# A change to a kernel

A Trainium2 kernel in raw Bass. Each change is traced through the code before it is run; then its result is given, and at the end why.

## The inputs

From the reference program:

~~~python
D_MODEL = 1024
BATCH = 1
SEQ = 256
DEPTH = 1
N_META = 16
N_HEADS = 16
N_KV_HEADS = 4
HEAD_DIM = 64
Q_PER_KV = N_HEADS // N_KV_HEADS
Q_DIM = N_HEADS * HEAD_DIM
KV_DIM = N_KV_HEADS * HEAD_DIM
WINDOW = 128
ATT_BLOCK = 128
N_BUCKETS = 32
MAX_DISTANCE = 128
SSM_EXPAND = 2
D_INNER = SSM_EXPAND * D_MODEL
SSM_HEAD_DIM = 64
N_SSM_HEADS = D_INNER // SSM_HEAD_DIM
N_GROUPS = 4
HEADS_PER_GROUP = N_SSM_HEADS // N_GROUPS
D_STATE = 128
CONV_WIDTH = 4
CONV_DIM = D_INNER + 2 * N_GROUPS * D_STATE
CHUNK = 128
DT_MIN = 0.001
DT_MAX = 0.1
N_EXPERTS = 32
TOP_K = 4
D_FF = D_MODEL
SWIGLU_ALPHA = 1.702
SWIGLU_LIMIT = 7.0
MOE_BLOCK = 256
N_BRANCHES = 2
EPS = 1e-5
IN_SIZES = (Q_DIM, KV_DIM, KV_DIM, D_INNER, CONV_DIM, N_SSM_HEADS, N_BRANCHES * D_MODEL)
IN_DIM = sum(IN_SIZES)
kernel_name = "hybrid_swa_ssd_moe_block"
_drawn_inputs = setup_inputs
def setup_inputs(seed: int = 0) -> dict:
    key = jax.random.key(seed)
    ks = jax.random.split(key, 24)
    def nrm(k, shape, scale):
        return jax.random.normal(k, shape, jnp.float32) * scale
    def gain(k, shape):
        return 1.0 + nrm(k, shape, 0.02)
    dt0 = jnp.exp(jax.random.uniform(ks[8], (DEPTH, N_SSM_HEADS), jnp.float32)
                  * (math.log(DT_MAX) - math.log(DT_MIN)) + math.log(DT_MIN))
    return {
        "x": nrm(ks[0], (BATCH, SEQ, D_MODEL), 1.0),
        "meta_tokens": nrm(ks[1], (N_META, D_MODEL), 1.0),
        "rel_bias": nrm(ks[2], (N_BUCKETS, N_HEADS), 0.5),
        "norm_mix_g": gain(ks[3], (DEPTH, D_MODEL)),
        "w_in": nrm(ks[4], (DEPTH, D_MODEL, IN_DIM), D_MODEL ** -0.5),
        "attn_sinks": nrm(ks[5], (DEPTH, N_HEADS), 0.5),
        "conv_w": nrm(ks[6], (DEPTH, CONV_WIDTH, CONV_DIM), CONV_WIDTH ** -0.5),
        "conv_b": nrm(ks[7], (DEPTH, CONV_DIM), 0.01),
        "dt_bias": dt0 + jnp.log(-jnp.expm1(-dt0)),
        "a_log": jnp.log(jax.random.uniform(ks[9], (DEPTH, N_SSM_HEADS), jnp.float32, 1.0, 16.0)),
        "d_skip": gain(ks[10], (DEPTH, N_SSM_HEADS)),
        "ssm_norm_g": gain(ks[11], (DEPTH, D_INNER)),
        "w_attn_br": nrm(ks[12], (DEPTH, Q_DIM, D_MODEL), Q_DIM ** -0.5),
        "w_ssm_br": nrm(ks[13], (DEPTH, D_INNER, D_MODEL), D_INNER ** -0.5),
        "w_out": nrm(ks[14], (DEPTH, D_MODEL, D_MODEL), D_MODEL ** -0.5),
        "norm_ffn_g": gain(ks[15], (DEPTH, D_MODEL)),
        "w_router": nrm(ks[16], (DEPTH, D_MODEL, N_EXPERTS), D_MODEL ** -0.5),
        "b_router": nrm(ks[17], (DEPTH, N_EXPERTS), 0.01),
        "w_exp_in": nrm(ks[18], (DEPTH, N_EXPERTS, D_MODEL, 2 * D_FF), D_MODEL ** -0.5),
        "b_exp_in": nrm(ks[19], (DEPTH, N_EXPERTS, 2 * D_FF), 0.01),
        "w_exp_out": nrm(ks[20], (DEPTH, N_EXPERTS, D_FF, D_MODEL), D_FF ** -0.5),
        "b_exp_out": nrm(ks[21], (DEPTH, N_EXPERTS, D_MODEL), 0.01),
        "norm_final_g": gain(ks[22], (D_MODEL,)),
    }
def setup_inputs(seed=0):
    import zlib
    import numpy as np
    out = dict(_drawn_inputs(seed))
    spreads = {}
    factors = {'attn_sinks': 8.0, 'b_exp_in': 8.0, 'b_exp_out': 8.0, 'norm_final_g': 2.83}
    for name, (base, spread) in spreads.items():
        noise = np.random.default_rng([zlib.crc32(name.encode()), seed]).standard_normal(out[name].shape)
        drawn = base * np.exp(spread * noise) if base else spread * noise
        out[name] = jnp.asarray(drawn.astype(out[name].dtype))
    for name, factor in factors.items():
        out[name] = (out[name] * factor).astype(out[name].dtype)
    return out
~~~

## The kernel

This version passes the check below. Parts that the changes do not touch are left out, as marked.

~~~python
import math
from contextlib import ExitStack
import numpy as np
import concourse.bass as bass
from concourse import mybir
F32 = mybir.dt.float32
BF16 = mybir.dt.bfloat16
U32 = mybir.dt.uint32
I32 = mybir.dt.int32
ALU = mybir.AluOpType
ACT = mybir.ActivationFunctionType
AX = mybir.AxisListType.X
P = 128
D = 1024
KT = D // P
META = 16
SEQ = 256
NT = META + SEQ
BLK = 128
# ... lines 20 to 30 left out
PASSES = SEQ // CAP
# ... lines 32 to 46 left out
LK = NT + META + BLK
def distance_one_hots():
    x = np.arange(VL)
    dist = NT - 1 - x
# ... lines 51 to 60 left out
class Chain:
    def __init__(self, eng, sem, base=0):
        self.eng, self.sem, self.base, self.n = eng, sem, base, 0
    def link(self, ins):
        self.n += 1
        ins.then_inc(self.sem, 1)
        self.eng.wait_ge(self.sem, self.base + self.n)
def hybrid_layer(nc, x, meta, rel, g_mix, w_in, sinks, conv_w, conv_b, dt_bias, a_log, d_skip, g_ssm,
                 w_att, w_ssm, w_out, g_ffn, w_rt, b_rt, w1, b1, w2, b2, g_fin, c_sq, c_oh, out):
    ctx = ExitStack()
    with ctx:
        def sb(name, shape, dt=F32):
            return ctx.enter_context(nc.sbuf_tensor(name, shape, dt))
        def sem(name):
            return ctx.enter_context(nc.semaphore(name))
        ring = sb("ring", [P, SLOTS, SLOT])
        squares = sb("squares", [P, 5, P])
        ident, tri_le, tri_gt, ones, iota2 = (squares[:, i, :] for i in range(5))
        wdt = sb("wdt", [P, KT, SH])
        wrt = sb("wrt", [P, KT, E])
# ... lines 81 to 83 left out
        col_gmix, col_gffn, col_gssm = cols[:, 120:128], cols[:, 128:136], cols[:, 136:152]
# ... lines 85 to 105 left out
        uT = at(0, KT, NT)
        yaT = at(2176, KT, SEQ)
        bT, cT = at(4224, G, NT), at(5312, G, NT)
        xTC = at(6400, 2, DI)
        bTC = at(10496, 2, G * NS)
        R = 11520
        qT = at(R, KT, SEQ)
        kT = at(R + 2048, KV // 2, NT)
        vTC = at(R + 3136, 3, KV * HD)
        toep = at(R + 3904, HEADS, LK)
        xin = at(R + 3904, 3, D)
        vT, dtT = at(6400, 2, NT), at(6400 + 2 * NT, NT)
        cumT = at(6400, 2, BLK)
# ... lines 119 to 128 left out
        xpre, cv, sg = spare_at(0, 2, 276), spare_at(552, 2, NT), spare_at(1096, 2, NT)
        xs = spare_at(1640, 3, NT)
        xm, xdec0 = [spare[:, 2456:2968], at(S0 + 5888, 512)], spare[:, 2968:3480]
        ztmp = spare_at(2 * SLOT, 2, 512)
        cumbc = at(S0, 2, HPG, BLK)
        em_tiles = [spare[:, 5120:6144].rearrange("p (h l) -> p h l", h=HPG), at(S0 + 2048, HPG, BLK)]
        early = [em_tiles[0], at(8448, HPG, BLK)]
# ... lines 136 to 140 left out
        yT = at(S0, 16, SEQ)
        mT = at(0, KT, SEQ)
# ... lines 143 to 147 left out
        u2T = at(R + 12288, KT, P)
# ... lines 149 to 153 left out
        glu, sig = at(4736, 2, 256), at(4224, 2, 256)
        s2 = wdt[:, :, :].rearrange("p k h -> p (k h)")
        gwt = rows[:, :, :]
        router_words = dts[:, :, :].rearrange("p a b -> p (a b)")
        lg, mk, left, off, expl = (router_words[:, 64 * i:64 * i + 64].rearrange("p (c e) -> p c e", c=2) for i in range(5))
        gsel0 = router_words[:, 320:448].rearrange("p (c n) -> p c n", c=2)
        usel = at(R + 12288, KT, CAP)
# ... lines 161 to 167 stand in the diff
        wtok = at(SM + 176, 2, 40)
        ident3 = at(SM + 256, 40)
        ofl = at(SM + 296, 8)
        maskb = at(SM + 304, 2, E, dt=BF16)
        tri_lt_b, ones_b = at(SM + 336, P, dt=BF16), at(SM + 400, P, dt=BF16)
        topv, negm, wsum = at(SM + 464, 2, 8), at(SM + 480, 2, 1), at(SM + 484, 2, 1)
        def ring_run(j):
            return ring[:, 4 * j:4 * j + 4, :].rearrange("p s w -> p (s w)")
        places = [at(6400, 2 * BUF), at(6400 + 2 * BUF, 2 * BUF), ring_run(2), ring_run(1), ring_run(0)]
# ... lines 177 to 182 stand in the diff
        slot_used = sem("slot_used")
        first_part = [sem(f"first_part{i}") for i in range(2 * PLACES)]
        last_part, last_quarter = [sem(f"last_part{i}") for i in range(8)], sem("last_quarter")
# ... lines 186 to 193 stand in the diff
        zeros_set, sq_done, ssq_ready, rstd_ready, un_ready, acc_final, tail_chain = (sem(n) for n in (
            "zeros_set", "sq_done", "ssq_ready", "rstd_ready", "un_ready", "acc_final", "tail_chain"))
        tile_ready, tile_saved = sem("tile_ready"), sem("tile_saved")
        rows_T, cols_saved, tab_ready, avec_ready, avec_saved = (sem(n) for n in (
            "rows_T", "cols_saved", "tab_ready", "avec_ready", "avec_saved"))
        cumT_saved, cum_out, fall_ready, cumbc_in = sem("cumT_saved"), sem("cum_out"), sem("fall_ready"), [sem(f"cumbc_in{i}") for i in range(2)]
        a_ready, cum_ready, decay_ready, alog_exp, nabs_ready, dt_exp = (sem(n) for n in (
            "a_ready", "cum_ready", "decay_ready", "alog_exp", "nabs_ready", "dt_exp"))
        qk_ready, logit_done, max_ready, exp_ready, p_ready, pt_ready, ptm_saved, ptb_saved, pv_ready, ya_saved = (
            sem(n) for n in ("qk_ready", "logit_done", "max_ready", "exp_ready", "p_ready", "pt_ready",
                             "ptm_saved", "ptb_saved", "pv_ready", "ya_saved"))
        conv_ready, csig_ready, xs_ready, tr_ready, tr_saved, xdec0_ready, st0_ready, st0_saved, z_ready, z_saved = (
            sem(n) for n in ("conv_ready", "csig_ready", "xs_ready", "tr_ready", "tr_saved", "xdec0_ready",
                             "st0_ready", "st0_saved", "z_ready", "z_saved"))
        cb_ready, e_ready, m_ready, y_ready, y_done, yn_ready = (sem(n) for n in (
            "cb_ready", "e_ready", "m_ready", "y_ready", "y_done", "yn_ready"))
        y_read, xdt_ready = sem("y_read"), sem("xdt_ready")
        gate_ready, gate_saved, branch_used, gsig_ready, m_done, h_ready, h_done = (sem(n) for n in (
            "gate_ready", "gate_saved", "branch_used", "gsig_ready", "m_done", "h_ready", "h_done"))
        u2_ready, u2_saved, u2_last_saved, lg_ready, b2_cleared, topexp_in, topexp_ready, mask_ready, rank_ready, u_ready = (
            sem(n) for n in ("u2_ready", "u2_saved", "u2_last_saved", "lg_ready", "b2_cleared", "topexp_in", "topexp_ready",
                             "mask_ready", "rank_ready", "u_ready"))
        wo_half, gat_part, usel_part = sem("wo_half"), sem("gat_part"), sem("usel_part")
        b1_ready, flag_ready, hid_ready = sem("b1_ready"), sem("flag_ready"), sem("hid_ready")
        g_ready, gat_ready, s2_ready, s2_saved, usel_ready, glu_ready, esig_ready, hs_ready, hT_ready, hT_saved = (
            sem(n) for n in ("g_ready", "gat_ready", "s2_ready", "s2_saved", "usel_ready", "glu_ready",
                             "esig_ready", "hs_ready", "hT_ready", "hT_saved"))
        b_ready, gw_ready, ye_saved, last_sc_ready, fin_ready = (sem(n) for n in (
            "b_ready", "gw_ready", "ye_saved", "last_sc_ready", "fin_ready"))
        def cols_of(w, c0, kt=KT, k0=0, n=256):
# ... lines 224 to 232 left out
        K8 = (lambda s: slot_view(s, KT, 256))
# ... lines 234 to 242 left out
        def att_branch_chunk(dp):
            parts = []
            for half in range(2):
                for j in range(2):
                    parts.append((lambda s, half=half, j=j: slot_view(s, KT, 256)[64 * half:64 * half + 64, 4 * j:4 * j + 4, :],
# ... lines 248 to 258 left out
        loaded_at, seen, before, held = [], [0] * SLOTS, [], [None] * SLOTS
        for n, parts in enumerate(chunks):
# ... lines 261 to 266 left out
        T_K, T_V = 0, 2
# ... lines 268 to 273 left out
        def conv_cols(i):
            return SEQ + 4 if 4 <= i < 8 else NT
# ... lines 276 to 278 left out
        def branch_done(dp):
            return branch_order.index((dp, 2)) + 1
# ... lines 281 to 285 left out
        for i, n in enumerate(cx):
            released[n] = (tile_ready, T_X + 2 * i + 2)
        for i, pair in enumerate(cz):
            for n in pair:
                released[n] = (z_ready, 2 * i + 2)
        for dp in range(4):
            for n in cg[dp]:
                released[n] = (gate_ready, 2 * dp + 2)
            for bi, n in enumerate((ca[dp], *cs[dp])):
                released[n] = (branch_used, branch_order.index((dp, bi)) + 1)
# ... lines 296 to 298 left out
        def cum_of(it):
            return bass.AP(cum_rows.tensor, it * HPG * BLK, [[0, P], [1, HPG * BLK]])
# ... lines 301 to 325 left out
        def _(sp):
            sp.dma_start(xin[0:META, 0, :], meta).then_inc(x_in[0], 16)
            for c in range(2):
                sp.dma_start(xin[:, c + 1, :], x[c * P:(c + 1) * P, :]).then_inc(x_in[c + 1], 16)
# ... lines 330 to 335 left out
            for n, parts in enumerate(chunks):
# ... lines 337 to 411 left out
        def _(pool):
# ... lines 413 to 424 left out
            pool.wait_ge(last_ssq, 1)
            pool.tensor_tensor(rstd[:, 2:3], ssq[:, 2:3], half_neg[:, 2:3], ALU.pow).then_inc(last_rstd, 1)
            for dst, src, n in ((dtb, dt_bias, SH), (alog, a_log, SH), (dskip, d_skip, SH), (brt, b_rt, E),
                                (sink_nat, sinks, HEADS)):
                pool.dma_start(dst[:, :], bass.AP(src.tensor, 0, [[0, P], [1, n]])).then_inc(vec_in, 16)
            pool.dma_start(wdt[:, :, :], cols_of(w_in, COL_DT, n=SH)).then_inc(vec_in, 16)
            pool.dma_start(wrt[:, :, :].rearrange("p (s k) e -> p s k e", k=4), w_rt.rearrange("(s p k) e -> p s k e", p=P, k=4)).then_inc(vec_in, 16)
            pool.wait_ge(avec_saved, 1)
            pool.dma_start(bias_rows, avec[0:HEADS, :, :]).then_inc(toep_out, 16)
            pool.wait_ge(toep_out, 16)
            pool.wait_ge(xT_ready, 8)
            def toeplitz(x0, half, n):
                return bass.AP(bias_rows.tensor, half * VL + x0, [[1, P], [2 * VL, HEADS], [1, n]])
            with nc.allow_non_contiguous_dma(reason="short runs of the bias"):
                pool.dma_start(toep[:, :, 0:META], toeplitz(0, 0, META)).then_inc(toep_in, 16)
                pool.dma_start(toep[:, :, META:NT], toeplitz(META, 1, SEQ)).then_inc(toep_in, 16)
                pool.dma_start(toep[:, :, NT:NT + META], toeplitz(BLK, 0, META)).then_inc(toep_in, 16)
                pool.dma_start(toep[:, :, NT + META:LK], toeplitz(BLK + META, 1, BLK)).then_inc(toep_in, 16)
            pool.wait_ge(cumT_saved, 1)
            with nc.allow_non_contiguous_dma(reason="rows of 512 bytes"):
                for g in range(G):
# ... lines 446 to 463 left out
        def _(act):
            sc = nc.scalar
            ch = Chain(act, act_chain)
            act.dma_start(ident, c_sq[:, 0, :]).then_inc(ident_in, 16)
# ... lines 468 to 472 left out
            for c, r in ((0, META), (1, P), (2, P)):
                act.wait_ge(x_in[c], 16)
                squared(sc.activation(uT.rearrange("p k n -> p (k n)")[0:r, 0:D], xin[0:r, c, :], ACT.Square,
                                      accum_out=ssq[0:r, c:c + 1]), c + 1)
            act.wait_ge(rstd_ready, 1)
            sc.activation(xin[0:META, 0, :], xin[0:META, 0, :], ACT.Copy, scale=rstd[0:META, 0:1]).then_inc(meta_ready, 1)
            act.wait_ge(rows_T, 1)
            ch.link(sc.activation(cols[:, 120:128], bank[4][:, 128:136], ACT.Copy))
            ch.link(sc.activation(cols[:, 0:120], bank[4][:, 0:120], ACT.Copy))
            ch.link(sc.activation(cols[:, 136:152], bank[4][:, 136:152], ACT.Copy))
            sc.activation(col_gffn.rearrange("p (s k) -> p k s", k=4), bank[4][:, 160:168].rearrange("p (k s) -> p k s", k=4),
                          ACT.Copy).then_inc(cols_saved, 1)
# ... lines 485 to 491 stand in the diff
            def saved(ins):
                ins.then_inc(tile_saved, 1)
            for j in range(2):
                b = tile(T_K + j)
                saved(sc.activation(kT[:, j, :], b[:, 0:NT], ACT.Copy))
            act.wait_ge(avec_ready, 1)
            ch.link(sc.activation(avec[0:HEADS, 0, :], bank[5][0:HEADS, 0:VL], ACT.Copy))
            sc.activation(avec[0:HEADS, 1, :], bank[6][0:HEADS, 0:VL], ACT.Copy).then_inc(avec_saved, 1)
            for j in range(2):
                saved(sc.activation(vT[:, j, :], tile(T_V + j)[:, 0:NT], ACT.Copy))
            saved(sc.activation(dtT[0:SH, :], tile(T_DT)[0:SH, 0:NT], ACT.Copy))
            act.wait_ge(pads_set, 1)
            for i in range(8):
                if i == 1:
                    saved(sc.activation(vTC[:, 1:3, :], tile(T_VT)[:, :].rearrange("p (c n) -> p c n", c=2), ACT.Copy))
                    b = tile(T_META)
                    ch.link(sc.activation(vTC[0:META, 0, :], b[0:META, 0:256], ACT.Copy))
                    ch.link(sc.activation(dts[0:META, 2, 0:SH], b[0:META, 256:256 + SH], ACT.Copy))
                    saved(sc.activation(dts[:, 2, SH:3 * SH], b[:, 256 + SH:256 + 3 * SH], ACT.Copy))
                saved(sc.activation(qT[:, i, ::-1], tile(T_Q[i])[:, 0:SEQ], ACT.Copy))
# ... lines 512 to 516 left out
            sc.activation(cumT[0:SH, :, :], bank[6][0:SH, 0:2 * BLK].rearrange("p (c l) -> p c l", c=2), ACT.Copy).then_inc(cumT_saved, 1)
            ch.link(sc.activation(pcum, bank[7][:, 0:96], ACT.Copy))
            sc.activation(decays[:, :, :, :], bank[7][:, 0:288].rearrange("p (a c h) -> p a c h", a=3, c=3),
                          ACT.Exp).then_inc(decay_ready, 1)
            def att_exp(t):
                act.wait_ge(max_ready, t + 1)
                for half in range(2):
                    for n, (a, b) in enumerate(((0, NT), (NT, LK))):
# ... lines 525 to 528 left out
            def att_save_pt(t):
# ... lines 530 to 532 left out
                for half in range(2):
                    ins = sc.activation(pT[:, half, 0:384], bank[4 + half][:, 0:384], ACT.Copy)
                    if half:
                        ins.then_inc(ptb_saved, 1)
            def att_save_y(t):
                act.wait_ge(pv_ready, t + 1)
                sc.activation(yaT[:, t, :].rearrange("p (c q) -> p c q", c=2)[:, :, ::-1],
                              bank[7][:, 0:SEQ].rearrange("p (c q) -> p c q", c=2), ACT.Copy).then_inc(ya_saved, 1)
            def gate_save(d):
                act.wait_ge(gate_ready, d + 1)
                sc.activation(gsig[:, d, :], bank[3 - d % 2][:, :], ACT.Copy).then_inc(gate_saved, 1)
            def ssd_fall(it, heads):
                g, c = divmod(it, 2)
                act.wait_ge(cumbc_in[it % 2], 16 * (it // 2) + 16)
                for h in heads:
                    n = 32 * (c + 1) + HPG * g + h
                    ins = sc.activation(cumbc_of(it)[:, h, :], cumbc_of(it)[:, h, :], ACT.Relu, bias=pcum[:, n:n + 1], scale=-1.0)
                if HPG - 1 in heads:
                    ins.then_inc(fall_ready, 1)
            def ssd_exp(it):
# ... lines 553 to 556 left out
                sc.activation(dst.rearrange("p h l -> p (h l)"), cumbc_at(it), ACT.Exp, scale=-1.0).then_inc(e_ready, 1)
# ... lines 558 to 577 left out
            def conv_evict(i):
# ... lines 579 to 582 left out
                saved(sc.activation(xpre[:, i % 2, 3 + NT - n:3 + NT], b[:, 0:n], ACT.Copy))
# ... lines 584 to 588 left out
            def conv_tr(i):
# ... lines 590 to 594 left out
                if i < 4:
                    ch.link(sc.activation(bTC[0:META, 0, i * P:(i + 1) * P], b[0:META, 0:P], ACT.Copy))
                    sc.activation(bTC[:, 1, i * P:(i + 1) * P], b[:, P:2 * P], ACT.Copy).then_inc(tr_saved, 1)
                else:
# ... lines 599 to 603 left out
                    ch.link(sc.activation(xm[j // 4 % 2][0:META, (j % 4) * P:(j % 4 + 1) * P], b[0:META, 0:P], ACT.Copy))
                    sc.activation(xTC[:, :, j * P:(j + 1) * P],
                                  b[:, P:3 * P].rearrange("p (c n) -> p c n", c=2), ACT.Copy).then_inc(tr_saved, 1)
            def st0_save(g):
                act.wait_ge(st0_ready, g + 1)
                sc.activation(hst[:, g, :], st0_bank[g][:, :], ACT.Copy).then_inc(st0_saved, 1)
            def z_evict(it):
# ... lines 611 to 615 left out
                sc.activation(ztmp[:, it % 2, :], z_bank(it)[:, :], ACT.Copy).then_inc(z_saved, 1)
# ... lines 617 to 649 left out
            for i in range(16):
                act.wait_ge(tile_ready, T_Y + i + 1)
                saved(sc.activation(yT[:, i, :], bank[4 + i % 4][:, 0:SEQ], ACT.Copy,
                                    scale=col_gssm[:, i:i + 1]))
# ... lines 654 to 657 left out
            def u2_save(group, c, ks):
                act.wait_ge(u2_ready, group)
                for k in ks:
                    ins = sc.activation(u2T[:, k, :], bank[4 + 2 * c + k // 4][:, P * (k % 4):P * (k % 4) + P],
                                        ACT.Copy, scale=col_gffn[:, k:k + 1])
                ins.then_inc(u2_saved, 1)
            def u_norm(c):
                act.wait_ge(u2_ready, 2 if c == 0 else 5)
                act.wait_ge(rstd_ready, 4 + c)
                sc.activation(acc[:, c, :], acc[:, c, :], ACT.Copy, scale=rstd[:, 4 + c:5 + c]).then_inc(u_ready, 1)
# ... lines 668 to 683 left out
            def s2_save(n):
                act.wait_ge(s2_ready, n + 1)
                sc.activation(s2, bank[6][:, 0:SEQ], ACT.Copy).then_inc(s2_saved, 1)
            def swish(t, half):
                act.wait_ge(glu_ready, t * 2 + half + 1)
                sc.activation(sig[:, half, :], glu[:, half, :], ACT.Sigmoid, scale=ALPHA).then_inc(esig_ready, 1)
            def hidden_save(t, half):
                act.wait_ge(hT_ready, t * 2 + half + 1)
                sc.activation(hT[:, half, :, :], bank[4 + half][:, 0:256].rearrange("p (b n) -> p b n", b=2),
                              ACT.Copy).then_inc(hT_saved, 1)
            def ye_save(t):
                act.wait_ge(slot_used, t * PARTS + PARTS)
                sc.activation(ysb, bank[6][:, :], ACT.Copy).then_inc(ye_saved, 1)
# ... lines 697 to 710 left out
            sc.activation(s2[:, 0:P], bank[6][:, 0:P], ACT.Copy).then_inc(ye_saved, 1)
            sc.activation(s2[:, P:SEQ], bank[6][:, P:SEQ], ACT.Copy).then_inc(s2_saved, 1)
# ... lines 713 to 725 left out
        def _(dve):
            v = nc.vector
            ch = Chain(dve, dve_chain)
            def done(ins, s, val):
                ins.then_inc(s, 1)
                dve.wait_ge(s, val)
            ch.link(v.memset(half_neg[:, :], -0.5))
            done(v.memset(ssq[:, :], 1.0), zeros_set, 1)
            done(v.memset(pT[:, :, :], 0.0), warm_set, 1)
            ch.link(v.memset(tab[NB:NB + 1, :, :], 1.0))
            dve.wait_ge(rel_in, 32)
            done(v.tensor_copy(tab[0:NB + 1, 1, :].rearrange("p (j r h) -> p j r h", j=2, r=4),
                               tab[0:NB + 1, 0, :].rearrange("p (j h r) -> p j r h", j=2, h=2)), tab_ready, 1)
            dve.wait_ge(sq_done, 2)
            done(v.tensor_scalar(ssq[:, 0:2], ssq[:, 0:2], 1.0 / D, EPS, ALU.mult, ALU.add), ssq_ready, 1)
            dve.wait_ge(sq_done, 3)
            done(v.tensor_scalar(ssq[:, 2:3], ssq[:, 2:3], 1.0 / D, EPS, ALU.mult, ALU.add), last_ssq, 1)
            for c in range(1, 3):
                if c == 1:
                    dve.wait_ge(rstd_ready, 1)
                else:
# ... lines 747 to 755 stand in the diff
            ch.link(v.tensor_copy(sink_p[:, :].rearrange("p (j r h) -> p j r h", j=2, r=4),
                                  sink_nat[:, :].rearrange("p (j h r) -> p j r h", j=2, h=2)))
            raw, nabs, ex, tt, acc1 = (dts[:, i, :] for i in (2, 3, 4, 5, 1))
            c3 = (lambda v_: v_.rearrange("p (c h) -> p c h", c=3))
            bc = (lambda v_: v_.unsqueeze(1).to_broadcast([P, 3, SH]))
            dve.wait_ge(tile_saved, T_META + 1)
            ch.link(v.tensor_tensor(c3(raw), c3(raw), bc(dtb[:, :]), ALU.add))
            ch.link(v.tensor_scalar(tt, raw, -1.0, None, ALU.mult))
            done(v.tensor_tensor(nabs, raw, tt, ALU.min), nabs_ready, 1)
# ... lines 765 to 776 left out
            for c, r in ((0, META), (1, P), (2, P)):
# ... lines 778 to 780 left out
            done(v.scalar_tensor_tensor(c3(aa), c3(dt), -1.0, bc(dts[:, 6, 0:SH]), ALU.mult, ALU.mult), a_ready, 1)
            dve.wait_ge(const_in, 16)
            dve.wait_ge(toep_in, 64)
            def att_max(t):
# ... lines 785 to 787 left out
                for half in range(2):
                    ins = v.scalar_tensor_tensor(logit[:, t % 2, half, :], bank[half][:, 0:LK],
                                                 HD ** -0.5, toep[:, 2 * t + half, :], ALU.mult, ALU.add)
                    done(ins, logit_done, 2 * t + half + 1)
# ... lines 792 to 794 left out
                ch.link(v.tensor_reduce(mx[:, :, 0], logit[:, t % 2, :, 0:NT], AX, ALU.max))
                ch.link(v.tensor_reduce(mx[:, :, 1], logit[:, t % 2, :, NT:LK], AX, ALU.max))
                sk = sink_p[:, 2 * t:2 * t + 2].unsqueeze(2).to_broadcast([P, 2, 2])
                ch.link(v.tensor_tensor(mx, mx, sk, ALU.max))
                ch.link(v.tensor_tensor(stats[:, 2, :].rearrange("p (h n) -> p h n", n=2), sk, mx, ALU.subtract))
                done(v.tensor_scalar(stats[:, 1, :], stats[:, 0, :], -1.0, None, ALU.mult), max_ready, t + 1)
            def att_norm(t):
# ... lines 802 to 804 left out
                for half in range(2):
                    for n, (a, b) in enumerate(((0, NT), (NT, LK))):
                        ins = v.tensor_scalar(logit[:, t % 2, half, a:b], logit[:, t % 2, half, a:b],
                                              stats[:, 5, 2 * half + n:2 * half + n + 1], None, ALU.mult)
                        if half and n:
                            done(ins, p_ready, t + 1)
                        else:
                            ch.link(ins)
            def att_meta(t):
# ... lines 814 to 816 left out
                done(v.tensor_copy(pT[0:META, :, 384:640], bank[6][0:META, :].rearrange("p (h n) -> p h n", h=2)),
# ... lines 818 to 827 left out
            done(v.memset(bTC[:, 0, :], 0.0), zeros_set, 2)
            def conv(i):
# ... lines 830 to 835 left out
                ch.link(v.tensor_scalar(o, xp[:, 0:NT], w(0), col_cb[:, ct:ct + 1], ALU.mult, ALU.add))
                for k in (1, 2):
                    ch.link(v.scalar_tensor_tensor(o, xp[:, k:k + NT], w(k), o, ALU.mult, ALU.add))
                done(v.scalar_tensor_tensor(o, xp[:, 3:3 + NT], w(3), o, ALU.mult, ALU.add), conv_ready, i + 1)
            def silu(i):
# ... lines 841 to 849 left out
                done(v.tensor_tensor(o, cv[:, i % 2, :], sg[:, i % 2, :], ALU.mult), xs_ready, i + 1)
            def xdecay0(g):
# ... lines 852 to 855 left out
                sc_ = (lambda v_: v_.unsqueeze(2).to_broadcast([META, HPG, HD]))
                ch.link(v.tensor_tensor(m(xdec0[0:META]), m(xm[g % 2][0:META]), sc_(dt[0:META, 8 * g:8 * g + 8]), ALU.mult))
                done(v.tensor_tensor(m(xdec0[0:META]), m(xdec0[0:META]),
                                     sc_(decays[0:META, 1, 0, 8 * g:8 * g + 8]), ALU.mult), xdec0_ready, g + 1)
            def heads(v_, h0=0):
                return v_.unsqueeze(2).to_broadcast([P, HPG, HD])
            def ssd_pre(it):
# ... lines 863 to 871 left out
                done(ins, xdt_ready, it + 1)
            def ssd_em(it):
# ... lines 874 to 876 left out
                done(v.tensor_tensor(em_of(it), early[it] if it < 2 else em_of(it),
                                     cb_low.unsqueeze(1).to_broadcast([P, HPG, BLK]), ALU.mult), m_ready, it + 1)
# ... lines 879 to 890 left out
            def group_scale(half):
                dve.wait_ge(sq_done, 3 + 4 * (half + 1))
                m = ssq[:, 4 * half:4 * half + 4]
                done(v.tensor_scalar(m, m, float(G) / DI, EPS, ALU.mult, ALU.add), ssq_ready, 2 + half)
            def group_norm(half):
                dve.wait_ge(rstd_ready, 2 + half)
                for it in range(4 * half, 4 * half + 4):
                    g, c = divmod(it, 2)
                    zz = zy[:, c, 512 * g:512 * g + 512]
                    done(v.tensor_scalar(zz, zz, rstd[:, it:it + 1], None, ALU.mult), yn_ready, it + 1)
            def ssd_read(it):
# ... lines 902 to 915 left out
                done(ins, y_read, it + 1)
            def ssd_post(it):
# ... lines 918 to 924 left out
                done(v.tensor_tensor(zz, zz, ysum, ALU.mult), y_done, it + 1)
# ... lines 926 to 937 left out
            ch.link(v.tensor_tensor(tri_lt_b, tri_le, ident, ALU.subtract))
# ... lines 939 to 942 left out
            for i in range(3):
                ch.link(v.tensor_copy(ident3[E * i:E * i + E, 0:E], ident[E * i:E * i + E, E * i:E * i + E]))
            dve.wait_ge(gsig_ready, 8)
            for d in range(8):
                if d == 4:
# ... lines 948 to 952 left out
                    done(v.tensor_copy(b1lo[0:E, :], b1raw[0:E, :]), b1_ready, 1)
                dve.wait_ge(branch_used, branch_done(d // 2))
                ch.link(v.tensor_tensor(gmul[:, d % 2, :], gsig[:, d, :], bank[d % 4][:, :], ALU.mult))
                done(v.tensor_tensor(mT[:, d, :], gmul[:, d % 2, 0:256], gmul[:, d % 2, 256:512], ALU.add), m_done, d + 1)
            def h_save(c, n, k0, k1, count):
                done(v.tensor_copy(acc[:, c, 512 * n + P * k0:512 * n + P * k1].rearrange("p (k q) -> p k q", q=P),
                                   bank[2 * c + n][:, :].rearrange("p (q k) -> p k q", k=4)[:, k0:k1, :]), h_done, count)
            def h_scale(c):
                dve.wait_ge(sq_done, 11 + 2 * c + 2)
                ch.link(v.tensor_tensor(ssq[:, 4 + c:5 + c], ssq[:, 2 * c:2 * c + 1], ssq[:, 2 * c + 1:2 * c + 2], ALU.add))
                done(v.tensor_scalar(ssq[:, 4 + c:5 + c], ssq[:, 4 + c:5 + c], 1.0 / D, EPS, ALU.mult, ALU.add), ssq_ready, 4 + c)
            def choose(c):
# ... lines 965 to 972 left out
                done(v.tensor_tensor(maskb[:, c, :], lg[:, c, :], left[:, c, :], ALU.not_equal), mask_ready, c + 1)
# ... lines 974 to 986 left out
            v.tensor_tensor(u2T[:, 6:8, :], bank[5][:, 256:512].rearrange("p (k n) -> p k n", k=2),
                            col_gffn[:, 6:8].unsqueeze(2).to_broadcast([P, 2, P]), ALU.mult).then_inc(u2_last_saved, 1)
            choose(1)
            done(v.tensor_scalar(off, mk, -1000.0, 1000.0, ALU.mult, ALU.add), topexp_in, 1)
# ... lines 991 to 996 left out
            done(v.tensor_scalar(ofl[:, 0:1].bitcast(I32), ofl[:, 1:2], float(CAP), None, ALU.is_gt), flag_ready, 1)
            def usel_first(part, b, ks):
                dve.wait_ge(gat_part, part)
                n = len(ks)
                done(v.tensor_tensor(usel[:, ks[0]:ks[0] + n, :], b[:, 0:CAP * n].rearrange("p (k s) -> p k s", k=n),
                                     col_gffn[:, ks[0]:ks[0] + n].unsqueeze(2).to_broadcast([P, n, CAP]), ALU.mult), usel_part, part)
# ... lines 1003 to 1008 left out
            ch.link(v.tensor_tensor(wtok[:, :, 0:E], expl, wsum.to_broadcast([P, 2, E]), ALU.mult))
# ... lines 1010 to 1013 left out
            def bias_row(col):
                v.tensor_copy(bsel[0:3 * E, :], ident3[0:3 * E, bass.ds(col, 1)].to_broadcast([3 * E, CAP])).then_inc(b_ready, 1)
# ... lines 1016 to 1021 left out
            def usel_save(n):
                dve.wait_ge(gat_ready, n)
                v.tensor_tensor(usel, bank[7][:, :].rearrange("p (k s) -> p k s", k=KT),
                                col_gffn.unsqueeze(2).to_broadcast([P, KT, CAP]), ALU.mult).then_inc(usel_ready, 1)
            def expert(t, e, last=False):
                for half in range(2):
# ... lines 1028 to 1032 left out
                    done(v.tensor_scalar(glu[:, half, :], hv[:, :, 0], LIMIT, None, ALU.min), glu_ready, t * 2 + half + 1)
# ... lines 1034 to 1047 left out
            def first_of_pass(b):
# ... lines 1049 to 1051 left out
                if b is None:
                    ch.link(v.memset(gwt, 0.0))
                    w2x = gwt.rearrange("p c (h s) -> p c h s", h=2)[:, :, :, 0:E]
                    v.tensor_copy(w2x, wtok[:, :, 0:E].unsqueeze(2).to_broadcast([P, 2, 2, E])).then_inc(gw_ready, 1)
# ... lines 1056 to 1097 left out
            for c in range(2):
                dve.wait_ge(sq_done, 15 + c + 2)
                tail.link(v.tensor_tensor(ssq[:, 4 + c:5 + c], ssq[:, 2 * c:2 * c + 1], ssq[:, 2 * c + 1:2 * c + 2], ALU.add))
                done(v.tensor_scalar(ssq[:, 4 + c:5 + c], ssq[:, 4 + c:5 + c], 1.0 / D, EPS, ALU.mult, ALU.add), ssq_ready, 6 + c)
# ... lines 1102 to 1107 left out
        def _(pe):
            tn = nc.tensor
            def mm(o, lhsT, rhs, first, last):
                return tn.matmul(o, lhsT, rhs, start=first, stop=last, skip_group_check=True)
# ... lines 1112 to 1114 left out
            pe.wait_ge(warm_set, 1)
# ... lines 1116 to 1118 left out
            tn.transpose(bank[4][:, 0:120], rows[0:120, 0, :], ident[0:120, 0:120])
            tn.transpose(bank[4][:, 128:152], rows[0:24, 1, :], ident[0:24, 0:24])
            for k in range(4):
                ins = tn.transpose(bank[4][:, 160 + 2 * k:162 + 2 * k], gffn2[0:2, k::4], ident[0:2, 0:2])
# ... lines 1123 to 1125 left out
                mm(bank[5][0:HEADS, 0:VL], tab[0:NB + 1, 1, :], ohs[0:NB + 1, 0, :], True, True)
                mm(bank[6][0:HEADS, 0:VL], tab[0:NB + 1, 1, :], ohs[0:NB + 1, 1, :], True, True).then_inc(avec_ready, 1)
            def tile(p):
                if p >= 4:
                    pe.wait_ge(tile_saved, p - 3)
                return bank[p % 4]
            def ready(ins):
# ... lines 1133 to 1155 stand in the diff
                        pe.wait_ge(uT_odd, k // 2 + 1)
                    ins = mm(b[:, 0:cols_n], w(k), uT[:, k, NT - cols_n:NT], k == 0, k == KT - 1)
                ready(ins)
            wkv = [slot_view(ckv[h] % FSLOTS, 4, 512) for h in range(2)]
            for j in range(2):
                project(T_K + j, ckv, lambda k, j=j: wkv[k // 4][:, k % 4, P * j:P * j + P], NT)
            bias_table()
            for j in range(2):
                project(T_V + j, ckv, lambda k, j=j: wkv[k // 4][:, k % 4, 256 + P * j:256 + P * j + P], NT)
            b = tile(T_DT)
            pe.wait_ge(vec_in, 7 * 16)
            for k in range(KT):
                ins = mm(b[0:SH, 0:NT], wdt[:, k, :], uT[:, k, :], k == 0, k == KT - 1)
            ready(ins)
            for i in range(8):
                if i == 1:
                    b, meta_b = tile(T_VT), tile(T_META)
                    pe.wait_ge(tile_saved, T_DT + 1)
                    for c in range(2):
                        for j in range(2):
                            ins = tn.transpose(b[:, 256 * c + P * j:256 * c + P * j + P], vT[:, j, META + BLK * c:META + BLK * c + BLK], ident)
                    ready(ins)
                    for j in range(2):
                        tn.transpose(meta_b[0:META, P * j:P * j + P], vT[:, j, 0:META], ident)
                    for c, (t0, t1) in enumerate(spans):
                        ins = tn.transpose(meta_b[0:t1 - t0, 256 + SH * c:256 + SH * c + SH], dtT[0:SH, t0:t1], ident[0:SH, 0:SH])
# ... lines 1182 to 1184 left out
                for k in range(KT):
                    if k % 4 == 0:
                        arrived(pe, cq[i // 4][k // 4])
                    for f in range(2):
                        ins = mm(b[HD * f:HD * f + HD, 0:SEQ], wq[k // 4][:, k % 4, f, i % 4, :], uT[:, k, META:NT], k == 0, k == KT - 1)
                ready(ins)
            pe.wait_ge(avec_saved, 1)
            def att_qk(t):
# ... lines 1193 to 1196 left out
                for queries, k1, c0 in ((slice(0, BLK), NT, 0), (slice(BLK, SEQ), META + BLK, NT)):
# ... lines 1198 to 1201 left out
            def att_transpose(t):
# ... lines 1203 to 1208 left out
                for half in range(2):
                    pr = logit[:, t % 2, half, :]
                    for i, k0 in enumerate((NT + META, META, META + BLK)):
                        tn.transpose(bank[4 + half][:, i * P:(i + 1) * P], pr[:, k0:k0 + P], ident)
                    for i, k0 in enumerate((NT, 0)):
                        ins = tn.transpose(bank[6][0:META, 256 * half + P * i:256 * half + P * i + P],
                                           pr[:, k0:k0 + META], ident)
                ins.then_inc(pt_ready, 1)
            def att_pv(t):
# ... lines 1218 to 1221 left out
                for half in range(2):
                    h = 2 * (t // 4) + half
                    o, vv = bank[7][64 * half:64 * half + 64, :], vTC[:, :, HD * h:HD * h + HD]
                    mm(o[:, 0:SEQ], vv[:, 0, :], pT[:, half, 384:640], True, False)
                    mm(o[:, 0:SEQ], vv[:, 1, :], pT[:, half, 0:256], False, False)
                    ins = mm(o[:, BLK:SEQ], vv[:, 2, :], pT[:, half, 256:384], False, True)
                ins.then_inc(pv_ready, 1)
            def gate_half(h):
# ... lines 1230 to 1234 left out
                wg = slot_view(n % FSLOTS, KT, 256)
                for k in range(KT):
                    ins = mm(bank[3 - d % 2][:, 256 * gi:256 * gi + 256], wg[:, k, P * (d % 2):P * (d % 2) + P],
                             uT[:, k, META:NT], k == 0, k == KT - 1)
# ... lines 1239 to 1248 left out
            for i, m in enumerate((tri_le, tri_gt, ones)):
                ins = mm(bank[7][:, 96 * i:96 * i + 96], m, aa, True, True)
            for c in range(2):
                ins = mm(bank[6][0:SH, BLK * c:BLK * c + BLK], aa[:, SH * (c + 1):SH * (c + 2)], tri_le, True, True)
# ... lines 1253 to 1264 left out
            def conv_transposes(i):
# ... lines 1266 to 1273 left out
                tn.transpose(b[0:META, 0:P], src[:, 0:META], ident)
                ins = tn.transpose(b[:, P:2 * P], src[:, META:META + BLK], ident)
                if i >= 8:
                    ins = tn.transpose(b[:, 2 * P:3 * P], src[:, META + BLK:NT], ident)
# ... lines 1278 to 1283 left out
            def z_tile(it):
                g, c = divmod(it, 2)
                t0 = META + BLK * c
                if it >= 2:
                    pe.wait_ge(z_saved, it - 1)
                for h in range(2):
                    wz = slot_view(cz[g][h] % FSLOTS, 4, 512)
                    arrived(pe, cz[g][h])
                    for k in range(4):
                        kk = 4 * h + k
                        ins = mm(z_bank(it)[:, :], uT[:, kk, t0:t0 + BLK], wz[:, k, :], kk == 0, kk == KT - 1)
                ins.then_inc(z_ready, 1)
            def ssd_cb(it):
                g, c = divmod(it, 2)
                t0 = META + BLK * c
# ... lines 1299 to 1302 left out
                mm(cb_bank(it), bT[:, g, t0:t0 + BLK], cT[:, g, t0:t0 + BLK], True, True).then_inc(cb_ready, 1)
            for i in range(24 + 5):
                if i == 3:
                    pe.wait_ge(gate_saved, 8)
                if i < 24:
                    n = cx[i // 2]
                    wx = slot_view(n % FSLOTS, KT, 256)
# ... lines 1310 to 1324 left out
            def ssd_y(it):
                g, c = divmod(it, 2)
                t0 = META + BLK * c
# ... lines 1328 to 1335 left out
                mm(bank[6][:, :], cT[:, g, t0:t0 + BLK], hst[:, g, :], True, True)
# ... lines 1337 to 1428 left out
            router(0, range(KT)).then_inc(lg_ready, 1)
# ... lines 1430 to 1662 left out
~~~

## The check

Each version is built for the chip and then run in the instruction-level simulator with its race detector on. The run must end, and the outputs must be finite and agree with the reference within bounds. A version can fail by a data race, a semaphore race, a deadlock, NaN or inf, wrong values, a read of memory that it has not written, or a refusal by the build. The simulator fills memory that was never written with NaN and refuses most reads of bytes that still belong to an earlier tile.

## Change 1, to the kernel above

~~~diff
--- before.py
+++ after.py
@@ -161,7 +161,7 @@
         hT = at(R + 12800, 2, 2, P)
         lin = hsw = at(3072, 2, 256)
         SM = R + 13312
-        xT_bank = [0, 1, 2, 3, 7, 4, 2, 3]
+        xT_banks, META_BANK = [1, 2, 3, 7], 5
         gsel = at(SM, 2, CAP, dt=BF16)
         bsel = at(SM + 64, CAP, dt=BF16)
         pos = at(SM + 96, 2, 40)
@@ -177,6 +177,8 @@
         UNITS, PLACES = 3 * E, len(places)
         gfin, fin = places[1][:, 0:D], places[1][:, D:3 * D].rearrange("p (c d) -> p c d", c=2)
         bank = [ctx.enter_context(nc.psum_tensor(f"bank{i}", [P, 512], F32)) for i in range(8)]
+        def xT_tokens(k):
+            return bank[xT_banks[k // 2]][:, SEQ * (k % 2):SEQ * (k % 2) + SEQ]
         bias_rows = nc.dram_tensor("bias_rows", (HEADS, 2, VL), F32, kind="Internal").ap()
         cum_rows = nc.dram_tensor("cum_rows", (G, 2, HPG, BLK), F32, kind="Internal").ap()
         slot_loaded = [sem(f"slot_loaded{i}") for i in range(SLOTS)]
@@ -186,8 +188,8 @@
         place_loaded = [sem(f"place_loaded{i}") for i in range(PLACES)]
         const_in, vec_in, row_in, rel_in = (sem(n) for n in ("const_in", "vec_in", "row_in", "rel_in"))
         x_in, ident_in = [sem(f"x_in{c}") for c in range(3)], sem("ident_in")
-        xT_ready, uT_even, uT_odd, warm_set, pads_set, last_ssq, last_rstd, meta_ready = (sem(n) for n in (
-            "xT_ready", "uT_even", "uT_odd", "warm_set", "pads_set", "last_ssq", "last_rstd", "meta_ready"))
+        xT_ready, xT_meta, uT_meta, uT_even, uT_odd, warm_set, pads_set, last_ssq, last_rstd, meta_ready = (sem(n) for n in (
+            "xT_ready", "xT_meta", "uT_meta", "uT_even", "uT_odd", "warm_set", "pads_set", "last_ssq", "last_rstd", "meta_ready"))
         toep_out, toep_in, xres_in, b1_in, b1_spread, b2_in, gfin_in, out_done = (sem(n) for n in (
             "toep_out", "toep_in", "xres_in", "b1_in", "b1_spread", "b2_in", "gfin_in", "out_done"))
         dve_chain, act_chain = sem("dve_chain"), sem("act_chain")
@@ -485,7 +487,7 @@
             act.wait_ge(cols_saved, 1)
             for k in range(0, KT, 2):
                 act.wait_ge(xT_ready, k + 1)
-                sc.activation(uT[:, k, :], bank[xT_bank[k]][:, 0:NT], ACT.Copy, scale=col_gmix[:, k:k + 1]).then_inc(uT_even, 1)
+                sc.activation(uT[:, k, META:NT], xT_tokens(k), ACT.Copy, scale=col_gmix[:, k:k + 1]).then_inc(uT_even, 1)
             def tile(p):
                 act.wait_ge(tile_ready, p + 1)
                 return bank[p % 4]
@@ -747,9 +749,12 @@
                     dve.wait_ge(last_rstd, 1)
                 done(v.tensor_scalar(xin[:, c, :], xin[:, c, :], rstd[:, c:c + 1], None, ALU.mult), un_ready, c)
             dve.wait_ge(cols_saved, 1)
+            dve.wait_ge(xT_meta, 1)
+            v.tensor_tensor(uT[:, :, 0:META], bank[META_BANK][:, 0:KT * META].rearrange("p (k n) -> p k n", k=KT),
+                            col_gmix.unsqueeze(2).to_broadcast([P, KT, META]), ALU.mult).then_inc(uT_meta, 1)
             for k in range(1, KT, 2):
                 dve.wait_ge(xT_ready, k + 1)
-                done(v.tensor_scalar(uT[:, k, :], bank[xT_bank[k]][:, 0:NT], col_gmix[:, k:k + 1], None, ALU.mult), uT_odd, k // 2 + 1)
+                done(v.tensor_scalar(uT[:, k, META:NT], xT_tokens(k), col_gmix[:, k:k + 1], None, ALU.mult), uT_odd, k // 2 + 1)
             ch.link(v.memset(vTC[:, :, :], 0.0))
             done(v.memset(dts[:, :, :], 0.0), pads_set, 1)
             dve.wait_ge(vec_in, 7 * 16)
@@ -1133,23 +1138,23 @@
                 ins.then_inc(tile_ready, 1)
             spans = ((0, META), (META, META + BLK), (META + BLK, NT))
             keep_busy(1)
-            pe.wait_ge(un_ready, 2)
+            pe.wait_ge(un_ready, 1)
+            for k in range(KT):
+                tn.transpose(xT_tokens(k)[:, 0:BLK], xin[:, 1, k * P:(k + 1) * P], ident)
             pe.wait_ge(meta_ready, 1)
             for k in range(KT):
-                if k == 5:
-                    pe.wait_ge(cols_saved, 1)
-                if k == 6:
-                    pe.wait_ge(uT_even, 2)
-                if k == 7:
-                    pe.wait_ge(uT_odd, 2)
-                for c, (t0, t1) in enumerate(spans):
-                    ins = tn.transpose(bank[xT_bank[k]][:, t0:t1], xin[0:t1 - t0, c, k * P:(k + 1) * P], ident[0:t1 - t0, 0:t1 - t0])
-                ins.then_inc(xT_ready, 1)
+                ins = tn.transpose(bank[META_BANK][:, META * k:META * k + META], xin[0:META, 0, k * P:(k + 1) * P], ident[0:META, 0:META])
+            ins.then_inc(xT_meta, 1)
+            pe.wait_ge(un_ready, 2)
+            for k in range(KT):
+                tn.transpose(xT_tokens(k)[:, BLK:SEQ], xin[:, 2, k * P:(k + 1) * P], ident).then_inc(xT_ready, 1)
             def project(p, ns, w, cols_n):
                 b = tile(p)
                 for k in range(KT):
                     if k % (KT // len(ns)) == 0:
                         arrived(pe, ns[k * len(ns) // KT])
+                    if p == T_K and k == 0:
+                        pe.wait_ge(uT_meta, 1)
                     if p == T_K and k % 2 == 0:
                         pe.wait_ge(uT_even, k // 2 + 1)
                     if p == T_K and k % 2 == 1:
~~~

### Trace

1. Hunks in order.
- Aliases: `xT_bank` (one bank per k) becomes `xT_banks = [1, 2, 3, 7]`, `META_BANK = 5`.
- Helper: `xT_tokens(k)` is half a bank, columns 256*(k%2) to +256 of `bank[xT_banks[k // 2]]`.
- Semaphores: `xT_meta` and `uT_meta` are new.
- ACT: even k copies only `uT[:, k, META:NT]` from its half bank.
- DVE: one new `tensor_tensor` fills `uT[:, :, 0:META]` from bank 5. Odd k copies the token part.
- PE: eight chunk-1 transposes after `un_ready` 1, eight meta transposes after `meta_ready`, then eight chunk-2 transposes after `un_ready` 2, each with +1 on `xT_ready`. The inner waits on `cols_saved`, `uT_even` and `uT_odd` go. `project` gains `pe.wait_ge(uT_meta, 1)`.

2. Shapes. For k=0 the tokens are bank 1 columns 0:256; k=1 has bank 1 columns 256:512; k=6 and k=7 have the halves of bank 7. Chunk 1 goes to the first 128 columns, chunk 2 to the next 128, so all 256 are written. Meta writes columns 16k to 16k+16 of bank 5, 128 in all, and the view `(k n)` with k=8 reads exactly those. Every output stays within one 2 KiB bank. The transposes are fp32 in and out.

3. Is the new DVE instruction legal? Its inputs are one PSUM tensor and `col_gmix`, [P, 8] in SBUF, broadcast to [P, 8, 16]. The Trainium skill's PSUM page allows a VectorE instruction one PSUM tensor input, and this has one. The output is fp32 SBUF, [P, 8, 16]. Legal.

4. Do the removed waits leave a hazard? `cols_saved` at k=5 guarded bank 4, which held the gain columns; bank 4 is no longer written here. `uT_even` 2 and `uT_odd` 2 guarded the reuse of banks 2 and 3 for k=6 and 7; there is no reuse now. Those waits have lost their object.

5. Does a later PE write overtake the reads? `project(T_K)` for j=0 writes bank 0, which nothing here reads. During it PE waits `uT_even` up to 4 and `uT_odd` up to 4, so all half-bank reads are done before j=1 writes bank 1 and before banks 2 and 3. `uT_meta` 1 is waited at k=0, before `bias_table()` writes bank 5. Bank 7 is also covered by those waits.

6. Does the meta write to `uT` meet the Square scratch? ACT squares into the first 1024 words of `uT`, overlapping k=0 to 3. DVE has waited `sq_done` 3 for all three squares before this point, then `cols_saved` 1. Ordered. DVE's meta columns 0:16 and its later token columns are disjoint, so the lack of a wait after `uT_meta` is harmless.

7. Does `xin` live long enough? Pool waits `xT_ready` 8 before loading `toep` over it. The eighth increment sits on the last chunk-2 transpose. The tensor engine page says MATMULs complete in program order, so chunk-1 and meta reads have also finished.

8. Can the waits form a cycle? DVE issues `un_ready` 1 and 2 before it waits `cols_saved` and `xT_meta`. ACT issues `meta_ready` before waiting `rows_T`, and PE's `rows_T` transposes precede this block. PE then gives `xT_meta` without needing anything from DVE beyond `un_ready` 1. `uT_meta` follows. No cycle, and each new semaphore has one increment and a wait for 1.

9. Chunk-2 loop, first trips. PE transposes k=0 into bank 1 columns 128:256 and raises `xT_ready` to 1. Next on PE, with no wait, comes k=1 into bank 1 columns 384:512. ACT's first trip is `act.wait_ge(xT_ready, k + 1)` with k=0, so value 1 releases its read of bank 1 columns 0:256 over 128 partitions. What orders ACT's read of bank 1 against PE's k=1 write to bank 1? PE waits for nothing after `un_ready` 2 until `project`; ACT asks only for 1. Nothing does. The bytes differ, but bank and quadrants are the same.

10. Middle trip. `xT_ready` 3 releases ACT on bank 2 columns 0:256 while PE is free to write k=3 at bank 2 columns 384:512. Last even trip: value 7 releases ACT on bank 7 while k=7 may be in flight into bank 7. If PE is ahead this later overlap may vanish, since a transpose is shorter than an ACT copy, but the k=0 release comes at the very moment the k=1 transpose follows.

11. The two readers. DVE reads k=1 from bank 1 columns 256:512 once `xT_ready` is 2. ACT may still be reading k=0 in bank 1. No semaphore separates them, since `uT_even` is waited only by PE. The same pair recurs in banks 2, 3 and 7. Before the change k=0 used bank 0 and k=1 bank 1, so these streams were apart.

12. Does disjointness of columns save it? The PSUM page says a collision goes by bank and 32-partition quadrant, not by address, and names TensorE write with ScalarE read, and ScalarE read with VectorE read, as colliding, with wrong data for the readers. All operands here cover all four quadrants. Disjoint columns therefore do not close it. Whether the simulator's detector works per bank or per byte is not settled by the printed lines; by bytes these accesses are clean.

13. Weighing. Shapes, values, new semaphores, `xin` and scratch lifetimes all close. The one open place is the half-bank packing: PE's write of odd k is unordered with ACT's read of even k in the same bank, and ACT and DVE reads of the same bank are unordered too. It is met first at bank 1, just after `xT_ready` reaches 1. The forecast is a PSUM bank conflict, reported as a data race, with the remaining doubt lying in how finely the detector looks.

Verdict before the run: it fails with a data race (chance of passing: 39 in 100).

### Result

The version failed with a data race.

~~~text
PsumBankConflict: PSUM bank conflict (core 0): Activation READ(bank1) and the earlier PE WRITE(bank1) both use PSUM bank 1, partitions 0-31, and nothing orders them: the earlier instruction is PE instruction #31 and engine Activation is only synchronized with PE instructions through #30.
Prior Instruction I-3035 :  PE Matmult out=[dt.float32@bank1_set+384:[[512, 128], [1, 128]]] in=[dt.float32@squares_set:[[640, 128], [1, 128]], dt.float32@arena_set+17600:[[25408, 128], [1, 128]]] start_tensor_calc=True stop_tensor_calc=True is_transpose=True tile_size=(128, 128) tile_position=(0, 0)  update:S[xT_ready]++1
Current Instruction I-707 : ACT Activation wait:S[xT_ready]>=1 out=[dt.float32@arena_set+16:[[25408, 128], [1, 256]]] in=[dt.float32@bank1_set:[[512, 128], [1, 256]], 0, dt.float32@cols_set+120:[[152, 128], [1, 1]], 0] func=ActivationFunctionType.Copy  update:S[uT_even]++1
~~~

## Trying a fix

Step 9 found it: I-707 waits `xT_ready` 1, ordering it through PE #30, while PE #31, the k=1 transpose at bank1+384, is unordered; both cover partitions 0-31. Step 11's ACT/DVE pairs need separate banks, and each reader needs its bank's last write.

~~~diff
--- before.py
+++ after.py
@@ -179,5 +179,6 @@
         bank = [ctx.enter_context(nc.psum_tensor(f"bank{i}", [P, 512], F32)) for i in range(8)]
         def xT_tokens(k):
-            return bank[xT_banks[k // 2]][:, SEQ * (k % 2):SEQ * (k % 2) + SEQ]
+            half = k // 2 % 2
+            return bank[xT_banks[2 * (k // 4) + k % 2]][:, SEQ * half:SEQ * half + SEQ]
         bias_rows = nc.dram_tensor("bias_rows", (HEADS, 2, VL), F32, kind="Internal").ap()
         cum_rows = nc.dram_tensor("cum_rows", (G, 2, HPG, BLK), F32, kind="Internal").ap()
@@ -487,5 +488,5 @@
             act.wait_ge(cols_saved, 1)
             for k in range(0, KT, 2):
-                act.wait_ge(xT_ready, k + 1)
+                act.wait_ge(xT_ready, 4 * (k // 4) + 3)
                 sc.activation(uT[:, k, META:NT], xT_tokens(k), ACT.Copy, scale=col_gmix[:, k:k + 1]).then_inc(uT_even, 1)
             def tile(p):
@@ -754,5 +755,5 @@
                             col_gmix.unsqueeze(2).to_broadcast([P, KT, META]), ALU.mult).then_inc(uT_meta, 1)
             for k in range(1, KT, 2):
-                dve.wait_ge(xT_ready, k + 1)
+                dve.wait_ge(xT_ready, 4 * (k // 4) + 4)
                 done(v.tensor_scalar(uT[:, k, META:NT], xT_tokens(k), col_gmix[:, k:k + 1], None, ALU.mult), uT_odd, k // 2 + 1)
             ch.link(v.memset(vTC[:, :, :], 0.0))
~~~

Banks 1 and 3 now hold k=0,2 and k=4,6 for ACT; banks 2 and 7 hold k=1,3 and k=5,7 for DVE. ACT waits for 3 or 7 and DVE for 4 or 8, the last write of each bank. PE raises all eight without waiting on these readers, so no cycle arises. `project` still waits for all reads before reusing the banks. The remaining risk is a hidden fault around bank 5 or in left-out lines. Chance of passing: 88 in 100.

The patched version passed the check.

The run confirms that the patched order and bank map pass; it was not run on a chip. The patch cures the fault: banks 1 and 3 have ACT as their reader here, 2 and 7 have DVE, each released after its last chunk-2 write. It gives up an overlap: ACT's k=0 copy now waits for `xT_ready` 3 instead of 1, and DVE's k=1 for 4 instead of 2. No run tested the bank map or the waits alone.

## Why change 1 failed

The deciding rule is that accesses by two engines conflict by bank and 32-partition quadrant, not by address. It comes from the Trainium skill's PSUM page, and the message applies it. Before the change adjacent k sat in different banks, and the `cols_saved`, `uT_even` and `uT_odd` waits guarded banks 4, 2 and 3.

A chip would be exposed too: the page reports an error and wrong data for a ScalarE read that overlaps a TensorE write there. Whether these two overlap in time on a chip was not run.

The trace in hindsight. Steps 9 and 12 decided it, and they hold. Step 12's open doubt, how finely the detector looks, is settled for this pair: it reports by bank and partitions although the columns are disjoint. Step 11's second fault, the unordered ACT and DVE reads of one bank, is a separate one on the printed lines. The message does not name it and it was not run alone; the patched version does not have it, since each of the four token banks has one reading engine there. Step 8 leans on a `rows_T` increment in left-out lines.

To carry over. When several tiles that had a PSUM bank each are packed into shared banks, check, for each 32-partition quadrant that the accesses share, that every TensorE write to the bank is ordered with each other engine's access to it, and that two engines do not read the bank without an order between them; disjoint columns do not separate them.
